# A change to a kernel

A Trainium2 kernel in raw Bass. Each change is traced through the code before it is run; then its result is given, and at the end why.

## The inputs

From the reference program:

~~~python
D_MODEL = 1024
BATCH = 1
SEQ = 256
DEPTH = 1
D_MIX = D_MODEL
CONV_WIDTH = D_MIX // 2
CONV_GROUPS = 8
CONV_K = 3
GLA_WIDTH = D_MIX - CONV_WIDTH
GLA_HEADS = 4
GLA_DV = GLA_WIDTH // GLA_HEADS
GLA_DK = GLA_DV // 2
GLA_RANK = 16
GLA_NORMALIZER = 16.0
GLA_CHUNK = 64
N_EXPERTS = 32
TOP_K = 4
D_FF = D_MODEL
SWIGLU_LIMIT = 7.0
SWIGLU_ALPHA = 1.702
MOE_BLOCK = 256
RMS_EPS = 1e-5
D_IN = 3 * CONV_WIDTH + 2 * GLA_HEADS * GLA_DK + 2 * GLA_WIDTH + GLA_RANK
kernel_name = "hybrid_conv_gla_moe_block"
_drawn_inputs = setup_inputs
def setup_inputs(seed: int = 0) -> dict:
    key = jax.random.key(seed)
    ks = jax.random.split(key, 17)
    f32 = jnp.float32
    def nrm(k, shape, scale):
        return jax.random.normal(k, shape, f32) * scale
    return {
        "x": nrm(ks[0], (BATCH, SEQ, D_MODEL), 1.0),
        "norm_mix_g": 1.0 + nrm(ks[1], (DEPTH, D_MODEL), 0.02),
        "w_in": nrm(ks[2], (DEPTH, D_MODEL, D_IN), D_MODEL ** -0.5),
        "conv_w": nrm(ks[3], (DEPTH, CONV_K, CONV_WIDTH), CONV_K ** -0.5),
        "w_gk_up": nrm(ks[4], (DEPTH, GLA_RANK, GLA_HEADS * GLA_DK), GLA_RANK ** -0.5),
        "b_gk_up": nrm(ks[5], (DEPTH, GLA_HEADS * GLA_DK), 0.1),
        "gla_norm_g": 1.0 + nrm(ks[6], (DEPTH, GLA_DV), 0.02),
        "w_out": nrm(ks[7], (DEPTH, D_MIX, D_MODEL), D_MIX ** -0.5),
        "norm_ffn_g": 1.0 + nrm(ks[8], (DEPTH, D_MODEL), 0.02),
        "w_router": nrm(ks[9], (DEPTH, D_MODEL, N_EXPERTS), D_MODEL ** -0.5),
        "b_router": nrm(ks[10], (DEPTH, N_EXPERTS), 0.01),
        "w_gate_up": nrm(ks[11], (DEPTH, N_EXPERTS, D_MODEL, 2 * D_FF), D_MODEL ** -0.5),
        "b_gate_up": nrm(ks[12], (DEPTH, N_EXPERTS, 2 * D_FF), 0.02),
        "w_down": nrm(ks[13], (DEPTH, N_EXPERTS, D_FF, D_MODEL), D_FF ** -0.5),
        "b_down": nrm(ks[14], (DEPTH, N_EXPERTS, D_MODEL), 0.02),
        "norm_final_g": 1.0 + nrm(ks[15], (D_MODEL,), 0.02),
    }
def setup_inputs(seed=0):
    import zlib
    import numpy as np
    out = dict(_drawn_inputs(seed))
    spreads = {}
    factors = {'gla_norm_g': 3.248,
     'b_router': 2.917,
     'b_gate_up': 6.225,
     'b_down': 7.204,
     'norm_final_g': 2.868}
    for name, (base, spread) in spreads.items():
        noise = np.random.default_rng([zlib.crc32(name.encode()), seed]).standard_normal(out[name].shape)
        drawn = base * np.exp(spread * noise) if base else spread * noise
        out[name] = jnp.asarray(drawn.astype(out[name].dtype))
    for name, factor in factors.items():
        out[name] = (out[name] * factor).astype(out[name].dtype)
    return out
~~~

## The kernel

This version passes the check below. Parts that the changes do not touch are left out, as marked.

~~~python
import numpy as np
import concourse.bass as bass
from concourse import mybir
from contextlib import ExitStack
P = 128
D = 1024
T = 256
TT = T // P
KT = D // P
CONV = 512
CT = CONV // P
TAPS = 3
# ... lines 13 to 15 left out
PAIRS = HEADS // 2
CH = 64
# ... lines 18 to 21 left out
E = 32
# ... lines 23 to 31 left out
SPLITS = P // E
assert SPLITS == 4
COL_BGK, COL_GLA, COL_CONV, COL_FFN = 0, 2, 3, 3 + TAPS * CT
NCOLS = COL_FFN + KT
FIRST_KS = ((0, 1), (1, 2), (2, 4), (4, KT))
GPAD = 64
CHUNK = 4096
SLOT_BYTES = 4 * CHUNK
RING = 12
# ... lines 41 to 43 left out
QK, VV, GG, UU, CC, BB, WO = range(7)
BLOCKED = (GG, UU, CC, BB)
PRODUCTS, SUMS, PARTS, QUADS = 7, 4, 4, 4
ITEM_CHUNKS = 6
HALF = 512
FREE = 11
ORDER = (FREE, 2, 3, 4, 5, 6, 7, 8, 9, 0, 1, 10)
IN_PARTS = {10: 2, 12: 4, 13: 2, 14: 2, 15: 2, 16: 2, 17: 2}
QUARTER = 256
# ... lines 53 to 62 left out
def mix_slot(m):
    return m % MIX_SLOTS
# ... lines 65 to 68 left out
LOAD_ORDER = load_order()
# ... lines 70 to 79 left out
        self.first, self.odd = first, odd
# ... lines 81 to 108 left out
def build(nc, x, x_cols, cols_in, w_qk, w_in, w_gk_down, w_gk_up, w_out, w_router, b_router, w_expert, b_gate_up, w_down_last, b_down, norm_final_g, out):
# ... lines 110 to 114 left out
    AX = mybir.AxisListType
# ... lines 116 to 119 left out
    with ctx:
        def sem(name):
            return ctx.enter_context(nc.semaphore(name))
        def at(name, shape, offset, dt=f32):
            return nc.alloc_sbuf_tensor_at(name, shape, dt, offset=LOW + offset)
        def row(names, offset, limit):
            made = []
            for name, shape, dt in names:
                made.append(at(name, shape, offset, dt))
                offset += -(-4 * int(np.prod(shape[1:])) // 32) * 32
            assert offset <= limit, (names[0][0], offset, limit)
            return made
        def slot_at(i):
            return KEPT + ORDER.index(i) * SLOT_BYTES
# ... lines 134 to 136 left out
        ring = [ring_pair[ORDER.index(i) // 2][:, ORDER.index(i) % 2 * CHUNK:(ORDER.index(i) % 2 + 1) * CHUNK] for i in range(RING)]
        xs = at("x_sb", [P, TT, D], 0)
        y_t = at("y_t", [P, KT, T], 8192)
# ... lines 140 to 145 left out
        (p_t, bdn, gates_t, bias_t, ident, ones, before, slot1, gates, rank1, chosen, table,
         cols, ss, ss3, rest, root, var, lnv, rstd, tmp2, eps_c, one_c, n_items, cnt, more, block_c, boff_c, exp_c, place, extra1,
         hot, n_f, lmax, four, ngt, ssh, minus_half) = row((
# ... lines 149 to 152 left out
             ("cols", [P, NCOLS], f32), ("ss", [P, TT], f32),
             ("ss3", [P, 3], f32), ("rest", [P, 2], f32), ("root", [P, TT], f32), ("var", [P, TT], f32), ("lnv", [P, TT], f32), ("rstd", [P, TT], f32), ("tmp2", [P, TT], f32),
             ("eps_c", [P, 1], f32), ("one_c", [P, 1], f32), ("n_items", [1, 2], i32), ("cnt", [E, 1], f32),
             ("more", [E, BLOCKS - 1], f32), ("block_c", [E, BLOCKS - 1], f32), ("boff_c", [E, BLOCKS - 1], f32),
             ("exp_c", [E, 1], f32), ("place", [E, BLOCKS - 1], f32), ("extra1", [E, EXTRA], f32),
             ("hot", [E, BLOCKS - 1, EXTRA], f32), ("n_f", [1, BLOCKS - 1], f32),
             ("lmax", [P, TT, 8], f32), ("four", [P, TT, 8], f32), ("ngt", [P, TT], f32), ("ssh", [P, 2, TT], f32), ("minus_half", [P, 1], f32)), 20480, KEPT)
        before_at = 20480 + 4 * 1024 + 2048 + 2 * 512
# ... lines 161 to 169 stand in the diff
            ("reset", [P, PAIRS * NCH, CH], f32), ("wgk", [P, KT, QUAD], f32), ("gkl", [P, T], f32)),
            slot_at(6), slot_end(6))
        qk, k_dec, q_dec, e_pos, k_row, wgu = row((
# ... lines 173 to 180 stand in the diff
        v_row, state, sc = row((
            ("v_row", [P, TT, HEADS * DV], f32), ("state", [P, NCH - 1, PAIRS, 2, DV], f32),
            ("sc", [P, TT, HEADS, P], f32)), slot_at(8), slot_end(8))
# ... lines 184 to 195 stand in the diff
        g_bc = at("g_bc", [P, D], slot_at(SPARE[0]) + 8192)
        slot1x = at("slot1x", [P, BLOCKS, P], slot_at(SPARE[0]) + 12288)
        act_last = at("act_last", [P, F // P, SLOTS], slot_at(SPARE[0]) + 14336)
        x_t_last = at("x_t_last", [P, KT, SLOTS], slot_at(SPARE[1]))
        p_t_last = at("p_t_last", [P, T], slot_at(SPARE[1]) + 2048)
# ... lines 201 to 206 left out
        bank = [ctx.enter_context(nc.psum_tensor(f"bank{i}", [P, 512], f32)) for i in range(4)]
# ... lines 208 to 215 left out
        s_late = sem("router_weights_loaded")
        s_bias = sem("expert_biases_loaded")
        s_gfin = sem("g_final_loaded")
        s_slot = [sem(f"slot{i}_loaded") for i in range(RING)]
# ... lines 220 to 225 left out
        s_ss = sem("squares_summed")
# ... lines 227 to 232 left out
        s_wr = sem("router_weights_scaled")
        s_h = sem("h_ready")
        s_tr = sem("transposed")
        s_trA = sem("transposed_kept_act")
# ... lines 237 to 243 left out
        s_prod = sem("block_product_ready")
# ... lines 245 to 248 left out
        s_quad = sem("quadrant_ready")
# ... lines 250 to 262 left out
        s_o = sem("o_ready")
        s_osq = sem("o_squared")
        s_ms = sem("o_mean_ready")
        s_or = sem("o_rsqrt_ready")
# ... lines 267 to 272 stand in the diff
        s_partk = sem("partial_logits_kept")
        s_id4 = sem("stacked_identity_ready")
        s_lg = sem("logits_ready")
        s_lgk = sem("logits_less_max")
# ... lines 277 to 322 left out
        s_fin = sem("out_ready_dve")
        s_fin1 = sem("out_ready_act")
        s_slot1x = sem("slot_table_ready")
        s_out = sem("out_stored")
# ... lines 327 to 334 stand in the diff
            return ring[mix_slot(c)][:, :].rearrange("p (k n) -> p k n", k=k)
        def w_block(c, m, half):
# ... lines 337 to 344 stand in the diff
        block = ctx.enter_context(nc.Block())
        @block.sync
        def _(sp):
            for i, (k0, k1) in enumerate(FIRST_KS):
                c = slice(GPAD + k0 * T if i else 0, GPAD + k1 * T)
                src = x_cols[P * c.start:P * c.stop].rearrange("(p n) -> p n", p=P)
                sp.dma_start(g_h[:, c], src).then_inc(s_xc[i], 16)
            sp.dma_start(wgk[:, :, :], w_gk_down.rearrange("p (k r) -> p k r", k=KT)).then_inc(s_small, 16)
            sp.dma_start(wgu[:, :, :], w_gk_up.rearrange("r (a p) -> r a p", p=P)).then_inc(s_small, 16)
            for t in range(TT):
                sp.dma_start(xs[:, t, :], x_v[:, t, :]).then_inc(s_x[t], 16)
            for c in range(1, MIX_CHUNKS):
                if c == MIX_SLOTS:
                    sp.dma_start(ring[FREE][:, :], w_expert[0, 0][:, 0:CHUNK]).then_inc(s_slot[FREE], 16)
                if c >= MIX_SLOTS:
                    sp.wait_ge(s_pj, PROJ.index((c - MIX_SLOTS, 1)) + 1)
                src = w_in[c - 1] if c < WO else w_out[c - WO]
                if c == VV:
                    h = slice(0, CHUNK // 2)
                    sp.dma_start(ring[mix_slot(VV)][:, h], src[:, h]).then_inc(s_v0, 16)
                    h = slice(CHUNK // 2, CHUNK)
                    sp.dma_start(ring[mix_slot(VV)][:, h], src[:, h]).then_inc(s_slot[mix_slot(VV)], 16)
                    continue
                sp.dma_start(ring[mix_slot(c)][:, :], src).then_inc(s_slot[mix_slot(c)], 16)
            def load(it, j, e, c=slice(0, CHUNK)):
                at_c = slice(j % 2 * CHUNK + c.start, j % 2 * CHUNK + c.stop)
                if isinstance(e, int):
                    src = w_expert[e, j // 2][:, at_c]
                else:
                    src = w_expert[ds(e, 1), j // 2, :, at_c].rearrange("e p n -> p (e n)")
                sp.dma_start(ring[expert_slot(it, j)][:, c], src).then_inc(s_slot[expert_slot(it, j)], 16)
            def load_loop():
                with sp.Fori(LOOP_FROM, LOOP_TO, 2) as first:
                    for odd in range(2):
                        for i in range(ITEM_CHUNKS // 2):
                            sp.wait_ge(s_used, first * ITEM_CHUNKS + (odd * ITEM_CHUNKS + 2 * i + 1 - RING + 1))
# ... lines 381 to 387 stand in the diff
                        load_loop()
                    continue
                if g > 0:
                    if g < 5:
                        sp.wait_ge(s_prod, PRODUCTS * g)
                    elif g == 5:
# ... lines 394 to 410 stand in the diff
                        sp.wait_ge(s_used, g - RING + 1)
                    if g in IN_PARTS:
                        parts = IN_PARTS[g]
# ... lines 414 to 420 stand in the diff
                                sp.wait_ge(s_quarter, p + 1)
                            else:
                                sp.wait_ge(s_half, g - RING)
                            load(it, j, it, slice(p * CHUNK // parts, (p + 1) * CHUNK // parts))
                    elif (it, j) in PIECES:
                        ends = PIECES[it, j]
                        for p in range(len(ends) - 1):
                            c = slice(ends[p], ends[p + 1])
                            at_c = slice(j % 2 * CHUNK + ends[p], j % 2 * CHUNK + ends[p + 1])
                            src = w_down_last[j - 4][:, c] if (it, j // 4) == (E - 1, 1) else w_expert[it, j // 2][:, at_c]
                            sp.dma_start(ring[expert_slot(it, j)][:, c], src).then_inc(s_piece[it, j][p], 16)
# ... lines 432 to 501 left out
        def _(act_e):
            act_e.preload_act_table_set("natural_log_exp_and_others")
            for i, (k0, k1) in enumerate(FIRST_KS):
                c = slice(k0 * HALF, k1 * HALF)
                src = w_qk[P * c.start:P * c.stop].rearrange("(p n) -> p n", p=P)
                act_e.dma_start(ring[mix_slot(QK)][:, c], src).then_inc(s_qk[i], 16)
            act_e.dma_start(cols[:, :], cols_in).then_inc(s_cols, 16)
            act_e.wait_ge(s_const, 1)
            def square_sum(t, junk):
                act_e.activation(junk, xs[:, t, :], ACT.Square, accum_out=ss[:, t:t + 1]).then_inc(s_ss, 1)
# ... lines 512 to 522 left out
            for t in range(TT):
                act_e.wait_ge(s_ss, t + 1)
                rsqrt(t, ss[:, t:t + 1], eps_c[:, 0:1])
            act_e.dma_start(wr[:, :, :], w_router.rearrange("p (k n) -> p k n", k=KT)).then_inc(s_late, 16)
            act_e.dma_start(br_bc[:, :], b_router.partition_broadcast(P)[:, 0, :]).then_inc(s_late, 16)
# ... lines 528 to 547 left out
            def keep_part(c, p, product, src):
                act_e.wait_ge(s_prod, PRODUCTS * c + product)
                act_e.copy(parts_of[:, p, :, :], src).then_inc(s_part, 1)
            def keep_parts(c):
                act_e.wait_ge(s_quad, QUADS * c)
# ... lines 553 to 558 left out
            act_e.wait_ge(s_quad, QUADS)
            act_e.activation(sil[:, :, :], g_t[:, :, :], ACT.Sigmoid).then_inc(s_sg, 1)
# ... lines 561 to 567 left out
            for i in range(2):
                act_e.wait_ge(s_ms, i + 1)
                o = o_r[:, 2 * i:2 * i + 2, :]
# ... lines 571 to 573 left out
                act_e.activation(o, o, ACT.Exp, scale=-0.5).then_inc(s_or, 1)
            keep_parts(3)
            def keep_x2(n, t, k0, k1, dst_bank):
                act_e.wait_ge(s_tr, n + 1)
                c0 = k0 % 4 * P
# ... lines 579 to 598 stand in the diff
            rsqrt(1, ss3[:, 2:3], rest[:, 0:1])
            act_e.wait_ge(s_lgk, 1)
            act_e.activation(ex[:, :, :], ex[:, :, :], ACT.Exp).then_inc(s_le, 1)
            for f in range(2):
                act_e.wait_ge(s_xg, 1)
# ... lines 604 to 608 left out
            def keep_p_t(it):
                act_e.wait_ge(s_pt, it + 1)
                act_e.copy(p_t_of(it)[:, :], bank[3][:, 0:T]).then_inc(s_ptk, 1)
# ... lines 612 to 683 left out
            def scale(t, c0, c1):
                act_e.activation(y_out[:, t, c0:c1], y_out[:, t, c0:c1], ACT.Copy, scale=rstd[:, t:t + 1]).then_inc(s_fin1, 1)
# ... lines 686 to 692 left out
        def _(dve):
# ... lines 694 to 699 left out
            def rstd_of(t, total, plus):
                c = slice(t, t + 1)
                dve.tensor_scalar(var[:, c], total, -0.5 / D, plus, ALU.mult, ALU.add).then_inc(s_rstd, 1)
                dve.wait_ge(s_rs, made[0] // 3 + 1)
                dve.wait_ge(s_rstd, made[0] + 1)
                dve.scalar_tensor_tensor(out=tmp2[:, c], in0=root[:, c], scalar=root[:, c], in1=var[:, c],
                                         op0=ALU.mult, op1=ALU.mult).then_inc(s_rstd, 1)
# ... lines 707 to 753 left out
            def quadrant(c, m, t, product, src, part):
                dst = quad_of((g_t, u_t, u_pad[:, :, TAPS - 1:], y_t)[c], m, t)
# ... lines 756 to 760 left out
                ins.then_inc(s_quad, 1)
# ... lines 762 to 791 left out
            dve.tensor_tensor(gk_c, lb_c[:, :, CH - 1:CH].broadcast_to([P, PAIRS * NCH, CH]), lb_c,
                              ALU.subtract).then_inc(s_cs, 1)
            dve.wait_ge(s_pkd, 3)
            dve.wait_ge(s_ex, 1)
            dve.scalar_tensor_tensor(out=q_dec[:, :, :], in0=qk[:, 0, :, :], scalar=DK ** -0.5, in1=e_pos[:, :, :],
                                     op0=ALU.mult, op1=ALU.mult).then_inc(s_dec, 1)
            dve.wait_ge(s_ex, 2)
            dve.tensor_tensor(k_dec[:, :, 0, :], qk[:, 1, :, :], e_neg[:, :, :], ALU.mult).then_inc(s_dec, 1)
            dve.wait_ge(s_ex, 3)
            dve.tensor_tensor(k_rem[:, :, :], qk[:, 1, :, :], e_rem[:, :, :], ALU.mult).then_inc(s_dec, 1)
# ... lines 802 to 806 left out
            dve.tensor_tensor(h_sums[:, 0, :, :], h_block(0, 1), h_block(0, 0), ALU.subtract).then_inc(s_ts, 1)
            dve.tensor_tensor(h_sums[:, 1, :, :], h_block(1, 1), h_block(0, 1), ALU.subtract).then_inc(s_ts, 1)
            sum_2(0)
            dve.wait_ge(s_ts, 1)
            dve.tensor_tensor(h_sums[:, 2, :, :], h_block(1, 1), h_sums[:, 0, :, :], ALU.subtract).then_inc(s_ts, 1)
            dve.wait_ge(s_ts, 3)
            dve.tensor_tensor(h_sums[:, 3, :, :], h_block(1, 0), h_sums[:, 2, :, :], ALU.subtract).then_inc(s_ts, 1)
# ... lines 814 to 822 left out
            def keep_scores(b):
                dve.wait_ge(s_sc, b + 1)
                src = bank[5 + b][:, :].rearrange("p (a t c) -> p t a c", a=PAIRS, t=TT)
                for c in range(2):
                    r = slice(CH * c, CH * (c + 1))
                    dve.tensor_copy(sc[r, :, b:HEADS:2, r], src[r, :, :, r]).then_inc(s_sck, 1)
            for n in range(NCH - 1):
                dve.wait_ge(s_kv, n + 1)
                kv = bank[(6, 7, 4)[n]][:, :].rearrange("p (a b v) -> p a b v", a=PAIRS, b=2)
                for b in range(2):
# ... lines 833 to 835 left out
                    else:
                        for a in range(PAIRS):
                            last = (n + 1) * CH - 1
# ... lines 839 to 850 left out
            dve.wait_ge(s_quad, QUADS)
            dve.scalar_tensor_tensor(out=sil[:, :, :], in0=sil[:, :, :], scalar=cols[:, COL_GLA:COL_GLA + 1], in1=g_t[:, :, :],
                                     op0=ALU.mult, op1=ALU.mult).then_inc(s_sil, 1)
# ... lines 854 to 857 left out
            def convolve(i):
                for j in range(TAPS):
                    for c in range(2 * i, 2 * i + 2):
                        w = cols[:, COL_CONV + j * CT + c:COL_CONV + j * CT + c + 1]
                        src = u_pad[:, c, j:j + T]
                        if j == 0:
                            ins = dve.tensor_scalar(conv[:, c, :], src, w, None, ALU.mult)
                        else:
# ... lines 866 to 871 stand in the diff
            quad_11(2)
            sum_1(3)
            sum_3(3)
            quad_22(2)
            quad_21(2)
            dve.wait_ge(s_quad, 2 * QUADS + 3)
            convolve(1)
            quad_12(2)
            dve.wait_ge(s_quad, 2 * QUADS + 4)
# ... lines 881 to 884 left out
            for i in range(2):
                r = slice(2 * i, 2 * i + 2)
                dve.wait_ge(s_or, i + 1)
                link(dve.tensor_tensor(o_r[:, r, :], bank[(7, 4)[i]][:, :].rearrange("p (a t) -> p a t", a=2),
# ... lines 889 to 903 stand in the diff
            def choose(t):
                link(dve.scalar_tensor_tensor(out=lg[:, t, :], in0=bank[4][:, t * E:(t + 1) * E], scalar=rstd[:, t:t + 1],
                                              in1=br_bc[:, :], op0=ALU.mult, op1=ALU.add))
                link(dve.max(out=lmax[:, t, :], in_=lg[:, t, :]))
                link(dve.tensor_copy(four[:, t, 0:TOP], lmax[:, t, 0:TOP]))
                link(dve.match_replace(out=left[:, t, :], in_to_replace=four[:, t, :], in_values=lg[:, t, :], imm_value=-BIG))
                dve.tensor_tensor(chosen[:, t, :], left[:, t, :], lg[:, t, :], ALU.not_equal).then_inc(s_cho, 1)
            def rank_and_place(t):
                dve.wait_ge(s_rk, t + 1)
                link(dve.scalar_tensor_tensor(out=rank1[:, t, :], in0=bank[5][:, t * E:(t + 1) * E], scalar=1.0,
                                              in1=chosen[:, t, :], op0=ALU.add, op1=ALU.mult))
# ... lines 915 to 928 stand in the diff
            link(dve.tensor_tensor(rest[:, 1:2], ss3[:, 0:1], ss3[:, 1:2], ALU.add))
# ... lines 930 to 936 stand in the diff
            rstd_of(1, ss3[:, 2:3], rest[:, 1:2])
            dve.wait_ge(s_lg, 2)
            choose(1)
            rank_and_place(1)
            link(dve.tensor_tensor(ex[:, :, :], lg[:, :, :], lmax[:, :, 0:1].broadcast_to([P, TT, E]), ALU.subtract))
            dve.sem_inc(s_lgk, 1)
            dve.wait_ge(s_le, 1)
            link(dve.tensor_tensor(ex[:, :, :], ex[:, :, :], chosen[:, :, :], ALU.mult))
            link(dve.tensor_reduce(ngt[:, :], ex[:, :, :], AX.X, ALU.add))
            link(dve.reciprocal(ngt[:, :], ngt[:, :]))
            dve.tensor_tensor(gates[:, :, :], ex[:, :, :],
                              ngt[:, :].rearrange("p (t a) -> p t a", a=1).broadcast_to([P, TT, E]), ALU.mult).then_inc(s_gtk, 1)
# ... lines 949 to 958 left out
            def keep_turned(it):
                dve.wait_ge(s_xT, it + 1)
                g = cols[:, COL_FFN:COL_FFN + KT].rearrange("p (a f s) -> p a f s", a=2, s=1)
                dve.tensor_tensor(x_t_of(it)[:, :, :].rearrange("p (a f) s -> p a f s", a=2),
                                  bank[3][:, :].rearrange("p (f a s) -> p a f s", f=4, a=2),
                                  g.broadcast_to([P, 2, 4, SLOTS]), ALU.mult).then_inc(s_xt, 1)
            dve.tensor_copy(gates4[:, :, :, :], gates[:, :, :].rearrange("p t (a e) -> p t a e", a=1)
                            .broadcast_to([P, TT, SPLITS, E])).then_inc(s_gtk, 1)
            for i in range(2):
                dve.wait_ge((s_xT_a, s_xT)[i], 1)
                f = slice(2 * i, 2 * i + 2)
                dve.tensor_tensor(x_t[:, :, :].rearrange("p (a f) s -> p a f s", a=2)[:, :, f, :],
                                  bank[(2, 4)[i]][:, 0:256].rearrange("p (f a s) -> p a f s", f=2, a=2),
                                  cols[:, COL_FFN:COL_FFN + KT].rearrange("p (a f s) -> p a f s", a=2, s=1)[:, :, f, :]
                                  .broadcast_to([P, 2, 2, SLOTS]), ALU.mult).then_inc((s_xt_a, s_xt)[i], 1)
            place_gates(0, slot1[:, :])
            dve.wait_ge(s_gt, 1)
            dve.tensor_copy(gates_t[:, :, :], bank[6][:, 0:T].rearrange("e (t p) -> e t p", t=TT)).then_inc(s_gtk, 1)
# ... lines 977 to 979 left out
            dve.wait_ge(s_bias, 16 * (1 + SPLITS))
            def place_extras():
                dve.wait_ge(s_pref, 1)
                link(dve.tensor_reduce(n_f[0:1, 0:1], bank[3][0:1, 64:64 + BLOCKS - 1], AX.X, ALU.add))
                dve.tensor_scalar(n_items[0:1, 0:1], n_f[0:1, 0:1], float(E), None, ALU.add).then_inc(s_items, 1)
# ... lines 985 to 999 left out
            def activate_half(it, e, h):
# ... lines 1001 to 1003 left out
                dve.tensor_tensor(gu_b[:, :, :, :],
                                  bank[2][:, :].rearrange("p (f a s) -> p a f s", a=2, f=4),
                                  bias_t[:, :, 4 * h:4 * h + 4, ds(e, 1)]
                                  .broadcast_to([P, 2, 4, SLOTS]), ALU.add).then_inc(s_gur, 1)
# ... lines 1008 to 1012 left out
                dve.scalar_tensor_tensor(out=gu_b[:, 1, :, :], in0=gu_b[:, 1, :, :], scalar=1.0,
                                         in1=gu_b[:, 0, :, :], op0=ALU.add, op1=ALU.mult).then_inc(s_um, 1)
                dve.wait_ge(s_sig, it * 2 + (h + 1))
                dve.wait_ge(s_um, it * 2 + (h + 1))
                dve.tensor_tensor(act_of(it)[:, 4 * h:4 * h + 4, :], act_of(it)[:, 4 * h:4 * h + 4, :], gu_b[:, 1, :, :],
                                  ALU.mult).then_inc(s_av, 1)
# ... lines 1019 to 1088 left out
            for nn in range(2):
                c0 = nn * HALF + QUARTER
# ... lines 1091 to 1093 left out
        def _(pe):
            mm = nc.tensor.matmul
# ... lines 1096 to 1125 left out
            def project_blocked(c):
# ... lines 1127 to 1160 left out
                elif c == 3:
                    pe.wait_ge(s_slot[mix_slot(WO)], 16)
# ... lines 1163 to 1171 left out
            for i, (k0, k1) in enumerate(FIRST_KS):
# ... lines 1173 to 1175 left out
                else:
                    project_qk((0, 1), range(k0, k1)).then_inc(s_pj, 1)
                    project_qk((2, 3), range(k0, k1)).then_inc(s_pj, 1)
# ... lines 1179 to 1212 left out
            for b in range(2):
# ... lines 1214 to 1216 left out
                for a in range(PAIRS):
                    for t in range(TT):
                        for c in range(2):
                            c0 = (a * TT + t) * P + c * CH
# ... lines 1221 to 1226 left out
            for b in range(2):
                for a in range(PAIRS):
                    for t in range(TT):
                        h = 2 * a + b
                        c0 = a * T + t * P
                        mm(bank[(7, 4)[b]][:, c0:c0 + P], v_row[:, t, h * DV:(h + 1) * DV], sc[:, t, h, :],
                           start=a == 0 and t == 0, stop=False, skip_group_check=True)
            for a in range(PAIRS):
                for n in range(1, NCH):
                    for b in range(2):
                        r = slice(DK * b, DK * (b + 1))
                        c0 = a * T + n * CH
# ... lines 1239 to 1243 left out
            for i in range(2):
                pe.wait_ge(s_osq, i + 1)
                mm(bank[5 + i][:, :], ones[:, :], o_sq[:, 2 * i:2 * i + 2, :].rearrange("p a t -> p (a t)"),
                   start=True, stop=True).then_inc(s_ms, 1)
            project_blocked(3)
            pe.wait_ge(s_ygla, 2)
# ... lines 1250 to 1274 stand in the diff
                ins.then_inc(s_tr, 1)
            def logits(t, k0, k1):
                for k in range(k0, k1):
                    ins = mm(bank[4][:, t * E:(t + 1) * E], h_t[:, k, t * P:(t + 1) * P], wr_g[:, k, :],
                             start=k == 0, stop=k == KT - 1)
                if k1 == KT:
                    ins.then_inc(s_lg, 1)
# ... lines 1282 to 1288 left out
            def sum_parts():
                pe.wait_ge(s_partk, 1)
                mm(bank[4][:, 0:E], parts_sb[:, :], ident4[:, :], start=True, stop=True).then_inc(s_lg, 1)
            def gather(ts=range(TT)):
                for t in ts:
                    for a in range(2):
                        ins = mm(bank[3][a * SLOTS:(a + 1) * SLOTS, :], p_row[:, t, :], xs[:, t, a * HALF:(a + 1) * HALF],
                                 start=t == 0, stop=t == TT - 1)
# ... lines 1297 to 1330 stand in the diff
            pe.wait_ge(s_p0, 1)
            mm(bank[5][:, E:2 * E], ones[:, :], chosen[:, 0, :], start=True, stop=False)
            gather([0])
            pe.wait_ge(s_cho, 2)
            mm(bank[5][:, E:2 * E], before[:, :], chosen[:, 1, :], start=False, stop=True).then_inc(s_rk, 1)
            for t in range(TT):
                ins = mm(bank[7][0:E, 256:257], chosen[:, t, :], ones[:, 0:1], start=t == 0, stop=t == TT - 1)
# ... lines 1338 to 1361 left out
            def count_extras():
# ... lines 1363 to 1365 left out
                mm(bank[3][0:1, 64:64 + nb], ones[0:E, 0:1], more[:, :], start=True, stop=True).then_inc(s_pref, 1)
# ... lines 1367 to 1374 left out
            def start_sums():
                pe.wait_ge(s_gtk, 3)
                pe.wait_ge(s_bias, 16 * (1 + SPLITS))
# ... lines 1378 to 1382 left out
            def gate_up(it, j, ks):
# ... lines 1384 to 1386 left out
                if 0 in ks and not in_pieces:
                    pe.wait_ge(s_slot[signal_slot(it, j)], expert_loaded(it, j))
# ... lines 1389 to 1403 left out
            def down(it, j, ks):
                w = weights(it, j)
                in_pieces = isinstance(it, int) and (it, j) in PIECES
                if 0 in ks and not in_pieces:
                    pe.wait_ge(s_slot[signal_slot(it, j)], expert_loaded(it, j))
# ... lines 1409 to 1440 left out
            def scatter(it):
                pe.wait_ge(s_z, number(it) + 1)
                first = isinstance(it, int) and it == 0
# ... lines 1444 to 1581 left out
def _lay_out(inputs):
# ... lines 1583 to 1586 left out
    qk = w[:, :, col0[QK]:col0[QK] + 512].reshape(P, CHUNK)
# ... lines 1588 to 1590 left out
    first = [np.concatenate([g_mix, columns[:, 0:FIRST_KS[0][1] * T]], axis=1)]
# ... lines 1592 to 1603 left out
    last = np.asarray(inputs["w_down"])[0, E - 1].reshape(KT, P, 2, 2, QUARTER)
# ... lines 1605 to 1627 left out
~~~

## The check

Each version is built for the chip and then run in the instruction-level simulator with its race detector on. The run must end, and the outputs must be finite and agree with the reference within bounds. A version can fail by a data race, a semaphore race, a deadlock, NaN or inf, wrong values, a read of memory that it has not written, or a refusal by the build. The simulator fills memory that was never written with NaN and refuses most reads of bytes that still belong to an earlier tile. The race detector takes semaphore waits and drains, with what follows from them, as order. Queue order serves between TensorE's matmuls and transposes, except in the row-tile case below; on another engine it does not order a compute instruction's write after an earlier compute instruction's read, whatever the distance. It also counts as data races, when nothing orders them, two engines on one PSUM bank and 32-partition quadrant, reads included; two matmuls from different row tiles of one tiling mode into one bank and quadrant; and two Pool instructions in which different Q7 cores both read or both write the same 16 partitions, the cores being counted from each operand's start partition. A wait on an engine's compute instruction covers its earlier compute instructions. Most reads of SBUF or PSUM bytes last written under another tensor's name are refused, padding included.

## Change 1, to the kernel above

~~~diff
--- before.py
+++ after.py
@@ -161,9 +161,9 @@
         table_at = before_at + 2 * 512 + 3 * 256
         g8 = at("g8", [KT, P], before_at)
         table_f = at("table_f", [1, 2 * TABLE], table_at)
-        br_bc, lg, left, ex = row((
-            ("br_bc", [P, E], f32), ("lg", [P, TT, E], f32), ("left", [P, TT, E], f32),
-            ("ex", [P, TT, E], f32)), 18432, 20480)
+        br_bc = at("br_bc", [P, E], before_at + 2 * 512)
+        lg, left, ex = row((("lg", [P, TT, E], f32), ("left", [P, TT, E], f32), ("ex", [P, TT, E], f32)), 18432, 20480)
+        out_sum = at("out_sum", [P, 4, 2 * P], 16384)
         gk, la, lb, e_neg, e_rem, k_rem, reset, wgk, gkl = row((
             ("gk", [P, PAIRS, T], f32), ("la", [P, PAIRS, T], f32), ("lb", [P, PAIRS, T], f32),
             ("e_neg", [P, PAIRS, T], f32), ("e_rem", [P, PAIRS, T], f32), ("k_rem", [P, PAIRS, T], f32),
@@ -173,8 +173,6 @@
             ("qk", [P, 2, PAIRS, T], f32), ("k_dec", [P, PAIRS, 2, T], f32), ("q_dec", [P, PAIRS, T], f32),
             ("e_pos", [P, PAIRS, T], f32), ("k_row", [P, TT, PAIRS * P], f32), ("wgu", [P, PAIRS, P], f32)),
             slot_at(7), slot_end(7))
-        o_r = qk[:, :, :, :].rearrange("p a b t -> p (a b) t")
-        o_sq = k_dec[:, :, :, :].rearrange("p a b t -> p (a b) t")
         h_sums = at("h_sums", [P, 4, 4, P], slot_at(6))
         parts_of = at("parts_of", [P, PARTS, 2, P], slot_at(6) + 8192)
         w_sum = at("w_sum", [P, 4, 2 * P], slot_at(6) + 12288)
@@ -184,12 +182,15 @@
         g_t, sil, conv, u_t = row((
             ("g_t", [P, HEADS, T], f32), ("sil", [P, HEADS, T], f32), ("conv", [P, CT, T], f32),
             ("u_t", [P, CT, T], f32)), slot_at(9), slot_end(9))
+        o_r = g_t
+        o_sq = y_t[:, 0:CT, :]
         junk = at("junk", [P, D], slot_at(9))
         diag = at("diag", [P, TT, P], slot_at(9) + 2 * 4096)
         g_h, u_pad, wr, wr_g, bc, parts_sb, ident4 = row((
             ("g_h", [P, GPAD + KT * T], f32), ("u_pad", [P, CT, T + TAPS - 1], f32), ("wr", [P, KT, E], f32),
             ("wr_g", [P, KT, E], f32), ("bc", [P, T], f32), ("parts_sb", [P, P], f32),
             ("ident4", [P, E], f32)), slot_at(10), slot_end(10))
+        y_sums = at("y_sums", [P, 2, 4, P], slot_at(10) + 4 * (GPAD + KT * T))
         g_mix = g_h[:, 0:KT]
         h_t = g_h[:, GPAD:GPAD + KT * T].rearrange("p (k t) -> p k t", k=KT)
         y_out = at("y_out", [P, TT, D], slot_at(SPARE[0]))
@@ -267,6 +268,9 @@
         s_sg = sem("sigmoid_of_g_ready")
         s_sil = sem("silu_ready")
         s_ygla = sem("y_gla_ready")
+        s_ys = sem("y_sum_ready")
+        s_wsum = sem("out_weight_sum_ready")
+        s_xo = sem("out_product_added")
         s_op = sem("out_projected")
         s_x2 = sem("x2_ready")
         s_parts = sem("partial_logits_ready")
@@ -327,8 +331,8 @@
         s_dve = sem("dve_step")
         s_pool = sem("pool_step")
         PROJ = [(QK, 0), (QK, 1), ("gk", 0), (VV, 0), (VV, 1)]
-        OUT_BANK = (5, 6, 1, 2, 7)
-        TURN_BANK = ((0, 3), (0, 6))
+        OUT_BANK = (1, 2, 7)
+        TURN_BANK = ((0, 3), (5, 6))
         def two_tiles(n):
             return bank[n % 4][:, :].rearrange("p (a t) -> p a t", a=2)
         def chunk_view(c, k):
@@ -337,8 +341,15 @@
             return chunk_view(BLOCKED[c], KT)[:, 4 * half:4 * half + 4, 2 * P * m:2 * P * (m + 1)]
         def h_block(half, t):
             return h_t[:, 4 * half:4 * half + 4, t * P:(t + 1) * P]
+        def out_block(m, half):
+            k = slice(0, CT) if half else slice(CT, KT)
+            return ring[mix_slot(WO)][:, :].rearrange("p (q k c) -> p q k c", q=2, k=KT)[:, m, k, :]
+        def y_block(half, t):
+            k = slice(0, CT) if half else slice(CT, KT)
+            return y_t[:, k, t * P:(t + 1) * P]
         def quad_of(x, m, t):
             return x[:, 2 * m:2 * m + 2, t * P:(t + 1) * P]
+        out_a, out_b, out_c, out_d = (bank[i][:, 0:2 * P] for i in (5, 6, 7, 4))
         acc_a, acc_b, acc_c, acc_d = (bank[i][:, 0:2 * P].rearrange("p (a t) -> p a t", a=2) for i in (1, 2, 3, 0))
         def weights(it, j):
             return ring[expert_slot(it, j)][:, :].rearrange("p (k a n) -> p k a n", k=4, a=2)
@@ -381,7 +392,7 @@
                             sp.dma_start(ring_pair[odd * ITEM_CHUNKS // 2 + i][:, :],
                                          w_expert[ds(first + odd, 1), i].rearrange("e p n -> p (e n)")).then_inc(
                                              s_slot[signal_slot(InLoop(first, odd), 2 * i)], 16)
-            for g in [0, 1, 2, 7, 3, 4, 5, 6] + list(range(8, len(LOAD_ORDER))):
+            for g in [0, 1, 2, 6, 7, 3, 4, 5] + list(range(8, len(LOAD_ORDER))):
                 it, j = LOAD_ORDER[g]
                 if it in PAIRED:
                     if g == LOOP_FROM * ITEM_CHUNKS:
@@ -394,17 +405,15 @@
                         sp.wait_ge(s_quad, QUADS * len(BLOCKED))
                     elif g == 6:
                         sp.wait_ge(s_o, 2)
-                        sp.wait_ge(s_ms, 2)
-                        sp.wait_ge(s_ygla, 2)
                     elif g == 7:
                         sp.wait_ge(s_o, 2)
                     elif g == 8:
                         sp.wait_ge(s_ygla, 2)
                         sp.wait_ge(s_quad, QUADS * len(BLOCKED))
                     elif g == 9:
-                        sp.wait_ge(s_op, 3)
+                        sp.wait_ge(s_prod, PRODUCTS * (len(BLOCKED) + 1))
                     elif g == 10:
-                        sp.wait_ge(s_op, 4)
+                        sp.wait_ge(s_op, 2)
                     elif g == 11:
                         sp.wait_ge(s_lg, 2)
                     elif g not in IN_PARTS:
@@ -414,7 +423,7 @@
                         for p in range(parts):
                             if g == 10:
                                 if p == 1:
-                                    sp.wait_ge(s_op, 5)
+                                    sp.wait_ge(s_op, 3)
                             elif p == parts - 1:
                                 sp.wait_ge(s_used, g - RING + 1)
                             elif g == RING:
@@ -579,20 +588,22 @@
                 act_e.copy(h_t[:, k0:k1, t * P:(t + 1) * P],
                            dst_bank[:, c0:c0 + (k1 - k0) * P].rearrange("p (a t) -> p a t", t=P)).then_inc(s_trA, 1)
             def square_part(i, c0, c1, junk):
-                act_e.wait_ge(s_x2, 2 + i + 1)
                 act_e.activation(junk, xs[:, 1, c0:c1], ACT.Square, accum_out=ss3[:, i:i + 1]).then_inc(s_ss, 1)
-            act_e.wait_ge(s_x2, 2)
-            square_sum(0, h_t[:, :, P:T])
-            act_e.wait_ge(s_ss, TT + 1)
+            keep_x2(0, 0, 0, 4, bank[0])
+            keep_x2(1, 1, 0, 4, bank[5])
+            act_e.wait_ge(s_xo, 9)
+            square_part(0, 0, 512, h_t[:, 4:8, P:T])
+            act_e.wait_ge(s_x2, 1)
+            square_sum(0, out_sum[:, :, :].rearrange("p k n -> p (k n)"))
+            act_e.wait_ge(s_ss, TT + 2)
             rsqrt(0, ss[:, 0:1], eps_c[:, 0:1])
-            keep_x2(0, 0, 0, 4, bank[0])
-            keep_x2(1, 0, 4, 8, bank[3])
+            keep_x2(2, 0, 4, 8, bank[3])
             act_e.wait_ge(s_parts, 1)
             act_e.copy(parts_sb[:, :], bank[4][:, P:2 * P]).then_inc(s_partk, 1)
-            square_part(0, 0, 512, h_t[:, 4:8, P:T])
-            keep_x2(2, 1, 0, 4, bank[0])
+            act_e.wait_ge(s_x2, 2)
             square_part(1, 512, 768, p_t[:, :])
             keep_x2(3, 1, 4, 6, bank[6])
+            act_e.wait_ge(s_x2, 3)
             square_part(2, 768, 1024, p_t[:, :])
             act_e.wait_ge(s_rest, 1)
             act_e.wait_ge(s_ss, TT + 4)
@@ -866,6 +877,14 @@
                             ins = dve.scalar_tensor_tensor(out=conv[:, c, :], in0=src, scalar=w, in1=conv[:, c, :],
                                                            op0=ALU.mult, op1=ALU.add)
                     link(ins)
+            dve.wait_ge(s_late, 16 * 2)
+            dve.tensor_tensor(wr_g[:, :, :], wr[:, :, :],
+                              cols[:, COL_FFN:COL_FFN + KT].rearrange("p (k a) -> p k a", a=1).broadcast_to([P, KT, E]),
+                              ALU.mult).then_inc(s_wr, 1)
+            dve.tensor_reduce(ident4[:, :], ident[:, :].rearrange("p (c e) -> p e c", c=SPLITS), AX.X, ALU.add).then_inc(s_id4, 1)
+            dve.wait_ge(s_slot[mix_slot(WO)], 16)
+            dve.tensor_tensor(out_sum[:, :, :], out_block(1, 0), out_block(1, 1), ALU.add).then_inc(s_wsum, 1)
+            dve.tensor_tensor(out_block(1, 0), out_block(0, 0), out_block(1, 0), ALU.subtract).then_inc(s_wsum, 1)
             sum_2(2)
             sum_4(2)
             dve.wait_ge(s_quad, 2 * QUADS)
@@ -889,15 +908,48 @@
                                        o_r[:, r, :], ALU.mult))
                 dve.tensor_tensor(y_t[:, CT + i:KT:2, :], o_r[:, r, :], sil[:, i:HEADS:2, :],
                                   ALU.mult).then_inc(s_ygla, 1)
+            dve.wait_ge(s_ygla, 2)
+            dve.tensor_tensor(y_sums[:, 0, :, :], y_block(0, 1), y_block(0, 0), ALU.subtract).then_inc(s_ys, 1)
             quad_11(3)
             quad_22(3)
             quad_21(3)
             quad_12(3)
-            dve.wait_ge(s_late, 16 * 2)
-            dve.tensor_tensor(wr_g[:, :, :], wr[:, :, :],
-                              cols[:, COL_FFN:COL_FFN + KT].rearrange("p (k a) -> p k a", a=1).broadcast_to([P, KT, E]),
-                              ALU.mult).then_inc(s_wr, 1)
-            dve.tensor_reduce(ident4[:, :], ident[:, :].rearrange("p (c e) -> p e c", c=SPLITS), AX.X, ALU.add).then_inc(s_id4, 1)
+            LAST_BLOCK = PRODUCTS * len(BLOCKED)
+            dve.wait_ge(s_quad, QUADS * len(BLOCKED))
+            dve.tensor_tensor(h_block(0, 1), y_block(1, 1), y_block(0, 1), ALU.subtract).then_inc(s_ys, 1)
+            dve.wait_ge(s_ys, 1)
+            dve.tensor_tensor(y_sums[:, 1, :, :], y_block(1, 1), y_sums[:, 0, :, :], ALU.subtract).then_inc(s_ys, 1)
+            dve.wait_ge(s_ys, 3)
+            dve.wait_ge(s_prod, LAST_BLOCK)
+            dve.tensor_tensor(h_block(1, 1), y_block(1, 0), y_sums[:, 1, :, :], ALU.subtract).then_inc(s_ys, 1)
+            def add_product(m, t, src):
+                c = slice(2 * P * m, 2 * P * (m + 1))
+                dve.tensor_tensor(xs[:, t, c], xs[:, t, c], src, ALU.add).then_inc(s_xo, 1)
+            dve.wait_ge(s_prod, LAST_BLOCK + 1)
+            add_product(0, 0, out_a)
+            dve.wait_ge(s_wsum, 1)
+            dve.tensor_tensor(out_block(0, 0), out_sum[:, :, :], out_block(0, 0), ALU.subtract).then_inc(s_wsum, 1)
+            dve.wait_ge(s_prod, LAST_BLOCK + 2)
+            add_product(1, 1, out_c)
+            dve.wait_ge(s_prod, LAST_BLOCK + 3)
+            dve.wait_ge(s_wsum, 3)
+            dve.tensor_tensor(out_block(0, 1), out_block(0, 1), out_block(0, 0), ALU.subtract).then_inc(s_wsum, 1)
+            dve.wait_ge(s_xo, 1)
+            add_product(0, 0, out_b)
+            dve.wait_ge(s_prod, LAST_BLOCK + 4)
+            dve.wait_ge(s_xo, 2)
+            add_product(1, 1, out_d)
+            dve.wait_ge(s_prod, LAST_BLOCK + 5)
+            add_product(0, 1, out_a)
+            add_product(1, 0, out_a)
+            dve.wait_ge(s_xo, 4)
+            add_product(1, 1, out_a)
+            dve.wait_ge(s_prod, LAST_BLOCK + 6)
+            dve.wait_ge(s_xo, 6)
+            add_product(1, 0, out_d)
+            dve.wait_ge(s_prod, LAST_BLOCK + 7)
+            dve.wait_ge(s_xo, 5)
+            add_product(0, 1, out_c)
             def add_out(n, t, c0, c1, src):
                 dve.wait_ge(s_op, n + 1)
                 dve.tensor_tensor(xs[:, t, c0:c1], xs[:, t, c0:c1], src, ALU.add).then_inc(s_x2, 1)
@@ -915,14 +967,12 @@
                 dve.tensor_scalar(p_row[:, t, :], slot1[:, 0:SLOTS], rank1[:, t, 0:1], rstd[:, t:t + 1],
                                   ALU.is_equal, ALU.mult).then_inc(s_p0, 1)
             dve.memset(four[:, :, TOP:8], BIG)
-            add_out(0, 0, 0, 512, bank[OUT_BANK[0]][:, :])
-            add_out(1, 0, 512, 1024, bank[OUT_BANK[1]][:, :])
-            dve.wait_ge(s_ss, TT + 1)
+            add_out(0, 0, 512, 1024, bank[OUT_BANK[0]][:, :])
+            dve.wait_ge(s_ss, TT + 2)
             rstd_of(0, ss[:, 0:1], -0.5 * EPS)
-            add_out(2, 1, 0, 512, bank[OUT_BANK[2]][:, :])
+            add_out(1, 1, 512, 768, bank[OUT_BANK[1]][:, 0:256])
             dve.wait_ge(s_lg, 1)
             choose(0)
-            add_out(3, 1, 512, 768, bank[OUT_BANK[3]][:, 0:256])
             dve.wait_ge(s_const, 3)
             rank_and_place(0)
             dve.wait_ge(s_ss, TT + 3)
@@ -930,7 +980,7 @@
             link(dve.tensor_scalar(rest[:, 0:1], rest[:, 1:2], 1.0 / D, EPS, ALU.mult, ALU.add))
             dve.tensor_scalar(rest[:, 1:2], rest[:, 0:1], -0.5, None, ALU.mult).then_inc(s_rest, 1)
             dve.wait_ge(s_rest, 1)
-            add_out(4, 1, 768, 1024, bank[OUT_BANK[4]][:, 0:256])
+            add_out(2, 1, 768, 1024, bank[OUT_BANK[2]][:, 0:256])
             dve.wait_ge(s_tr, 5)
             dve.tensor_copy(h_t[:, 6:8, P:T], bank[6][:, 2 * P:4 * P].rearrange("p (a t) -> p a t", a=2)).then_inc(s_trD, 1)
             dve.wait_ge(s_ss, TT + 4)
@@ -1250,25 +1300,41 @@
             def idle(n):
                 for _ in range(n):
                     mm(bank[1][:, 0:P], ones[:, :], before[:, :], start=True, stop=True)
-            def out_project(t, n, q, js, last):
-                w = ring[mix_slot(WO + n)][:, :].rearrange("p (q k c) -> p q k c", q=2, k=KT)[:, q, :, :]
-                if (t, n, q) == (0, 1, 0):
+            def multiply_rows(acc, y, w, first, last):
+                for k in range(CT):
+                    ins = mm(acc, y[:, k, :], w[:, k, :], start=first and k == 0, stop=last and k == CT - 1, skip_group_check=True)
+                ins.then_inc(s_prod, 1)
+            def out_project_blocked():
+                multiply_rows(out_a, y_block(0, 0), out_block(0, 0), True, False)
+                pe.wait_ge(s_wsum, 1)
+                pe.wait_ge(s_ys, 1)
+                multiply_rows(out_c, y_sums[:, 0, :, :], out_sum, True, False)
+                pe.wait_ge(s_quad, QUADS * 3 + 3)
+                multiply_rows(out_b, y_block(1, 0), out_block(0, 1), True, True)
+                pe.wait_ge(s_wsum, 2)
+                pe.wait_ge(s_ys, 2)
+                multiply_rows(out_d, h_block(0, 1), out_block(1, 0), True, False)
+                pe.wait_ge(s_ys, 3)
+                pe.wait_ge(s_wsum, 3)
+                pe.wait_ge(s_xo, 1)
+                multiply_rows(out_a, y_sums[:, 1, :, :], out_block(0, 0), False, True)
+                pe.wait_ge(s_ys, 4)
+                pe.wait_ge(s_xo, 4)
+                multiply_rows(out_d, h_block(1, 1), out_block(1, 1), False, True)
+                pe.wait_ge(s_quad, QUADS * 4)
+                pe.wait_ge(s_wsum, 4)
+                multiply_rows(out_c, y_block(1, 1), out_block(0, 1), False, True)
+            def out_project(t, q, js):
+                w = ring[mix_slot(WO + 1)][:, :].rearrange("p (q k c) -> p q k c", q=2, k=KT)[:, q, :, :]
+                if (t, q) == (0, 0) and 0 in js:
                     pe.wait_ge(s_slot[mix_slot(WO + 1)], 16 * 2)
-                ks = list(range(CT, KT)) + list(range(CT))
-                for j in js:
-                    k = ks[j]
-                    if t == 0 and n == 0 and k in (0, 2):
-                        pe.wait_ge(s_quad, QUADS * 3 + k + 1)
-                    if t == 1 and n == 0 and k == 0:
-                        pe.wait_ge(s_quad, QUADS * 4)
-                    dst = bank[OUT_BANK[4 if (t, n, q) == (1, 1, 1) else 2 * t + n]]
-                    c0 = 0 if (t, n) == (1, 1) else 256 * q
-                    ins = mm(dst[:, c0:c0 + 256], y_t[:, k, t * P:(t + 1) * P], w[:, k, :],
-                             start=j == 0, stop=j == KT - 1)
-                if last:
+                dst = bank[OUT_BANK[t + q if t else 0]]
+                c0 = 0 if t else 256 * q
+                for k in js:
+                    ins = mm(dst[:, c0:c0 + 256], y_t[:, k, t * P:(t + 1) * P], w[:, k, :], start=k == 0, stop=k == KT - 1)
+                if KT - 1 in js and (t, q) != (0, 0):
                     ins.then_inc(s_op, 1)
-            def transpose_x(t, k0, k1, ready):
-                pe.wait_ge(s_x2, ready)
+            def transpose_x(t, k0, k1):
                 for k in range(k0, k1):
                     ins = nc.tensor.transpose(bank[TURN_BANK[t][k // 4]][:, k % 4 * P:(k % 4 + 1) * P],
                                               xs[:, t, k * P:(k + 1) * P], ident[:, :])
@@ -1297,34 +1363,36 @@
                 if TT - 1 in ts:
                     ins.then_inc(s_xg, 1)
             every = range(KT)
-            out_project(0, 0, 0, every, False)
-            out_project(0, 0, 1, every, True)
-            out_project(0, 1, 0, every, False)
-            out_project(0, 1, 1, every, True)
-            out_project(1, 0, 0, every, False)
-            transpose_x(0, 0, 4, 1)
-            transpose_x(0, 4, 8, 2)
-            out_project(1, 0, 1, range(KT // 2), False)
+            out_project_blocked()
+            out_project(0, 0, range(4))
+            pe.wait_ge(s_xo, 8)
+            transpose_x(0, 0, 4)
+            out_project(0, 0, range(4, KT))
+            pe.wait_ge(s_xo, 9)
+            transpose_x(1, 0, 4)
+            out_project(0, 1, every)
+            out_project(1, 0, range(4))
+            pe.wait_ge(s_x2, 1)
+            transpose_x(0, 4, 8)
+            out_project(1, 0, range(4, KT))
             pe.wait_ge(s_wr, 1)
-            out_project(1, 0, 1, range(KT // 2, KT), True)
-            pe.wait_ge(s_trA, 2)
+            pe.wait_ge(s_trA, 3)
             logits_in_parts()
             pe.wait_ge(s_id4, 1)
-            out_project(1, 1, 0, range(0, 3), False)
+            out_project(1, 1, range(3))
             sum_parts()
-            out_project(1, 1, 0, range(3, KT), True)
+            pe.wait_ge(s_x2, 2)
+            transpose_x(1, 4, 6)
+            out_project(1, 1, range(3, 6))
             pe.wait_ge(s_const, 3)
-            transpose_x(1, 0, 4, 3)
             pe.wait_ge(s_cho, 1)
             mm(bank[5][:, 0:E], before[:, :], chosen[:, 0, :], start=True, stop=True).then_inc(s_rk, 1)
-            pe.wait_ge(s_trA, 3)
             logits(1, 0, 4)
-            out_project(1, 1, 1, range(0, 4), False)
-            transpose_x(1, 4, 6, 4)
-            out_project(1, 1, 1, range(4, KT), True)
+            out_project(1, 1, range(6, KT))
             pe.wait_ge(s_trA, 4)
             logits(1, 4, 6)
-            transpose_x(1, 6, 8, 5)
+            pe.wait_ge(s_x2, 3)
+            transpose_x(1, 6, 8)
             idle(2)
             pe.wait_ge(s_trD, 1)
             logits(1, 6, 8)
~~~

### Trace

1. The hunks, in order.
- SBUF names: `br_bc` moves to `before_at + 2 * 512`; `out_sum` is added at 16384; `o_r` becomes `g_t`; `o_sq` becomes `y_t[:, 0:CT, :]`; `y_sums` is added in slot 10 behind `g_h`.
- Semaphores `s_ys`, `s_wsum`, `s_xo` are added. `OUT_BANK` becomes (1, 2, 7), `TURN_BANK` ((0, 3), (5, 6)), and `out_a..out_d` are banks 5, 6, 7, 4.
- SP: load order and the waits for g = 6, 9, 10 change.
- ACT: squares and `keep_x2` are reordered, and `square_sum` uses `out_sum` as junk.
- DVE: `wr_g` and `ident4` move earlier; weight sums, y sums and nine `add_product` are added; three `add_out` remain.
- PE: seven block products replace the first 512 output columns; the rest is reordered.

2. Is the algebra right? Let A11, A12, A21, A22 be y_block(0,0), (1,0), (0,1), (1,1), and B11, B21, B12, B22 be out_block(0,0), (0,1), (1,0), (1,1).
The products are P1 = A11·B11, P2 = (A21−A11)(B12+B22), P3 = A12·B21, P4 = (A22−A21)(B11−B12), P5 = (A22−A21+A11)(B12+B22−B11), P6 = (A12−A22+A21−A11)B22, P7 = A22(B21−B12−B22+B11).
C11 = P1+P3. With U = P1+P5, expansion gives C22 = U+P2+P4, C12 = U+P4+P6, C21 = U+P2+P7. `out_a` accumulates U, `out_d` P4+P6, `out_c` P2+P7, and the nine adds send exactly these to the four targets. The values are right.

3. PSUM banks of the products. P1 in bank 5 and P3 in bank 6 follow `pe.wait_ge(s_ygla, 2)`; DVE reaches that count only after `s_or`, so ACT's reads of the mean banks and DVE's reads of banks 7 and 4 are over.
P5 rewrites bank 5 after `s_xo` 1 (add of P1). P6 rewrites bank 4 after `s_xo` 4 (the add of `out_d`). P7 rewrites bank 7, read by add 2, also behind 4. The Trainium skill says a matmul without first_mm adds where the bit is set; nothing else starts a group in these banks meanwhile.

4. `s_xo`: targets (m,t) are 1:(0,0), 2:(1,1), 3:(0,0), 4:(1,1), 5:(0,1), 6:(1,0), 7:(1,1), 8:(1,0), 9:(0,1). Repeated targets wait 1, 2, 4, 6 and 5 respectively, which cover their earlier writes. `transpose_x(0, 0, 4)` waits 8 and needs 1, 3, 6, 8; `transpose_x(1, 0, 4)` waits 9. These counts agree.

5. `s_tr` order on PE is t0 k0-4, t1 k0-4, t0 k4-8, t1 k4-6, t1 k6-8; the ACT calls 0..3 and DVE's wait 5 use that order, with banks 0, 5, 3, 6, 6. PE's rank matmul into bank 5 follows `s_trA` 3, so the copy from bank 5 is done. `s_op` counts out(0,1)=1, out(1,0)=2, out(1,1)=3, matching `add_out` 0, 1, 2. Bank 7 is reused by out(1,1) after `s_xo` 9. `idle` writes bank 1 after `s_x2` 3. No bank conflict here.

6. `s_ss`: `square_part(0)` gives TT+1, `square_sum(0)` TT+2, then TT+3 and TT+4. The two waits for TT+1 were moved to suit. `out_sum` as junk spans 16384 to 20480 and overlaps `lg`, `left`, `ex` from 18432; DVE writes `lg` only after waiting TT+2, and ACT writes the junk only after `s_x2` 1, behind all reads of `out_sum`. Closed.

7. New places. `y_sums` begins at 4·(64+2048) = 8448 in slot 10, the address of `u_pad`, and takes 4096 of its 4128 bytes; it stops before `wr` at 12576. The linked convolutions lie before its write. `br_bc` takes the first 128 bytes of `gates` by the printed offsets; `gates` is written after `choose(1)` and the `s_le` wait. What lies at 16384 in the left-out lines cannot be checked.

8. Loads. g = 9 waits `s_prod` 35 = 28 + 7, so all reads of the slot-0 weights are over. g = 10 part 0 waits `s_op` 2 (q = 0 finished), part 1 waits 3. g = 6 waits only `s_o` 2, which suits a slot that no longer holds `o_r` and `o_sq`.

9. `o_r` on `g_t`: ACT writes it after `s_ms`, while DVE reads `g_t` in the `sil` product. Whether a wait carries `s_sil` or a later DVE count to ACT's write lies in left-out lines; it stays open.

10. The weight sums on DVE, adjacent in program order:
`dve.tensor_tensor(out_sum[:, :, :], out_block(1, 0), out_block(1, 1), ALU.add).then_inc(s_wsum, 1)`
`dve.tensor_tensor(out_block(1, 0), out_block(0, 0), out_block(1, 0), ALU.subtract).then_inc(s_wsum, 1)`
The first reads `out_block(1, 0)`: slot 0, q = 1, k 4..7, 1024 floats per partition. The second overwrites exactly those floats. What orders that write after the first's read? Only `dve.wait_ge(s_slot[mix_slot(WO)], 16)` stands ahead of both; nothing stands between. The increment to `s_wsum` 1 is not awaited before the second. By the check's rule, queue order on VectorE does not order a write after an earlier read. The Trainium skill's VectorE page says the drain does not make a same-engine read-after-write safe without a semaphore; its measurement, too, concerns read-after-write. The pair is unordered on every schedule.

11. Do the other in-place sums have the same gap? `out_block(0, 0)` is rewritten after `s_prod` 29, and DVE has waited `s_ys` 3, an increment of a later DVE instruction, which covers the earlier reading sum. `out_block(0, 1)` waits `s_wsum` 3 and `s_prod` 31. `h_block(1, 1)` waits `s_ys` 3. Of these sums, only the first pair lacks a wait.

12. Deadlock: PE's `s_x2` 1 needs `s_op` 1, already issued; DVE's TT+2 needs ACT with `s_tr` 2 and `s_x2` 1; PE's `s_trA` 3 needs ACT after those. No cycle appears.

13. Weighing: algebra, counts and banks hold. The write to `out_block(1, 0)` straight after a read of it on the same engine has no wait, and does not depend on timing. The open `g_t` reuse would be of the same kind. The forecast is a data race, reported on the second weight sum.

Verdict before the run: it fails with a data race (chance of passing: 17 in 100).

### Result

The version passed the check. It also gave the right result on a Trainium2 chip.

## Why change 1 passed

A near version failed with a data race:

~~~text
PsumBankConflict: PSUM bank conflict (core 0): DVE READ(y0) and the earlier PE WRITE(y0) both use PSUM bank 4, partitions 0-31, and nothing orders them: the earlier instruction is PE instruction #428 and engine DVE is only synchronized with PE instructions through #422.
Prior Instruction I-2246 :  PE Matmult out=[dt.float32@y0_set+32:[[1024, 128], [1, 32]]] in=[dt.float32@wr_g_141_set+96:[[256, 128], [1, 32]], dt.float32@g_h_138_set+960:[[2112, 128], [1, 128]]] start_tensor_calc=False stop_tensor_calc=False tile_size=(128, 128) tile_position=(0, 0) 
[cut]
~~~

From that version to this one:

~~~diff
--- before.py
+++ after.py
@@ -1384,9 +1384,9 @@
             pe.wait_ge(s_x2, 2)
             transpose_x(1, 4, 6)
-            logits(1, 0, 4)
             out_project(1, 1, range(3, 6))
             pe.wait_ge(s_const, 3)
             pe.wait_ge(s_cho, 1)
             mm(bank[5][:, 0:E], before[:, :], chosen[:, 0, :], start=True, stop=True).then_inc(s_rk, 1)
+            logits(1, 0, 4)
             out_project(1, 1, range(6, KT))
             pe.wait_ge(s_trA, 4)
~~~

The riskiest place is PSUM bank 4 around the router logits. `choose(0)` reads `bank[4][:, t * E:(t + 1) * E]` on DVE while PE is next to write the neighbouring columns with `logits(1, 0, 4)`. Different columns do not help: the rule, in the Trainium skill's PSUM page and in the message, is bank and 32-partition quadrant.

The order comes from `pe.wait_ge(s_cho, 1)`. `choose` increments `s_cho` on its last instruction, after the linked read of bank 4. In this version `logits(1, 0, 4)` follows that wait; in the near version it stood before it.

The message's PE write has 32 columns at offset 32, `wr_g` at 96 = 3·32 and `g_h` at 960 = 64 + 3·256 + 128, so it is k = 3 of `logits(1, 0, 4)`. The DVE instruction is cut off; it is likely the read in `choose(0)`. The counts fit: if #422 is `sum_parts`, which gives `s_lg` 1, two transposes and four matmuls end at #428.

The adjacent weight sums on DVE also passed and gave the right result on the chip. Why the detector accepts their write after a read is not shown.

The trace in hindsight. Step 10 decided the forecast. It called the write of `out_block(1, 0)` after the preceding read unordered on every schedule, and the run reported nothing. The step did not weigh that the second instruction, `dve.tensor_tensor(out_block(1, 0), out_block(0, 0), out_block(1, 0), ALU.subtract)`, itself reads the same bytes in place. Nothing shown tells whether this is what satisfies the detector; read literally, the check's rule forbids the pair.

For the chip, step 10 leaned on a read-after-write measurement. The Trainium skill's VectorE page describes the drain as a start-to-start gap, which bears on a write after a read differently from data visibility, though it adds that an unheld instruction starts earlier.

Step 5 said "No bank conflict here" without visiting bank 4, shared by `choose(0)` and `logits(1, 0, 4)`. The printed `pe.wait_ge(s_cho, 1)` ahead of the latter would have closed it.

To carry over. When TensorE work is reordered, check each matmul that shares a PSUM bank and quadrant with a pending DVE read, whatever the columns, and find the wait that follows that read. Do not carry a read-after-write measurement over to a write after a read.
